# A change to a kernel

A Trainium2 kernel in Tile for eight cores. Each change is traced through the code before it is run; then its result is given, and at the end why.

## The inputs

From the reference program:

~~~python
D_MODEL = 2048
BATCH = 1
SEQ = 512
DEPTH = 1
D_MIX = D_MODEL
CHUNK = 128
SGU_GROUPS = 8
SGU_DIM = (D_MIX // 2) // SGU_GROUPS
SGU_WIDTH = SGU_GROUPS * SGU_DIM
HEAD_DIM = 64
N_Q_HEADS = (D_MIX // 2) // HEAD_DIM
N_KV_HEADS = 2
WINDOW = 128
ATTN_WIDTH = N_Q_HEADS * HEAD_DIM
KV_WIDTH = N_KV_HEADS * HEAD_DIM
IN_WIDTH = 2 * SGU_WIDTH + ATTN_WIDTH + 2 * KV_WIDTH
PEER_HEADS = 8
N_KEYS = 128
N_EXPERTS = N_KEYS * N_KEYS
PEER_TOPK = 16
D_QUERY = 256
EXPERT_BLOCK = 128
EPS = 1e-6
kernel_name = "hybrid_gmlp_swa_sink_peer_block"
_first_inputs = setup_float32
_narrow_inputs = setup_float32
_drawn_inputs = setup_float32
def setup_float32(seed: int = 0) -> dict:
    key = jax.random.key(0)
    ks = jax.random.split(key, 16)
    L = DEPTH
    def nrm(k, shape, scale):
        return jax.random.normal(k, shape, jnp.float32) * scale
    return {
        "x": nrm(ks[0], (BATCH, SEQ, D_MODEL), 1.0),
        "norm1_g": 1.0 + nrm(ks[1], (L, D_MODEL), 0.01),
        "w_in": nrm(ks[2], (L, D_MODEL, IN_WIDTH), D_MODEL ** -0.5),
        "sgu_ln_g": 1.0 + nrm(ks[3], (L, SGU_GROUPS, SGU_DIM), 0.01),
        "sgu_ln_b": nrm(ks[4], (L, SGU_GROUPS, SGU_DIM), 0.01),
        "w_spatial": nrm(ks[5], (L, SGU_GROUPS, CHUNK, CHUNK), CHUNK ** -0.5),
        "b_spatial": 1.0 + nrm(ks[6], (L, SGU_GROUPS, CHUNK), 0.01),
        "attn_sinks": nrm(ks[7], (L, N_Q_HEADS), 0.5),
        "w_out": nrm(ks[8], (L, D_MIX, D_MODEL), D_MIX ** -0.5),
        "norm2_g": 1.0 + nrm(ks[9], (L, D_MODEL), 0.01),
        "w_query": nrm(ks[10], (L, D_MODEL, PEER_HEADS * D_QUERY), D_MODEL ** -0.5),
        "sub_keys": nrm(ks[11], (L, 2, N_KEYS, D_QUERY // 2), (D_QUERY // 2) ** -0.5),
        "expert_down": nrm(ks[12], (L, N_EXPERTS, D_MODEL), D_MODEL ** -0.5),
        "expert_up": nrm(ks[13], (L, N_EXPERTS, D_MODEL), PEER_HEADS ** -0.5),
        "norm_f_g": 1.0 + nrm(ks[14], (D_MODEL,), 0.01),
    }
def setup_float32(seed=0):
    import zlib
    import numpy as np
    out = dict(_first_inputs(seed))
    spreads = {}
    factors = {}
    for name, (base, spread) in spreads.items():
        noise = np.random.default_rng([zlib.crc32(name.encode()), seed]).standard_normal(out[name].shape)
        drawn = base * np.exp(spread * noise) if base else spread * noise
        out[name] = __import__('jax').numpy.asarray(drawn.astype(out[name].dtype))
    for name, factor in factors.items():
        out[name] = (out[name] * factor).astype(out[name].dtype)
    return out
def setup_float32(seed=0):
    out = dict(_narrow_inputs(seed))
    wider = {'norm1_g': 4.32,
     'sgu_ln_g': 7.29,
     'sgu_ln_b': 7.58,
     'b_spatial': 5.83,
     'attn_sinks': 11.51,
     'norm2_g': 3.79,
     'norm_f_g': 6.27}
    for name, times in wider.items():
        mean = out[name].mean()
        out[name] = (mean + times * (out[name] - mean)).astype(out[name].dtype)
    return out
def setup_float32(seed=0):
    import zlib
    import numpy as np
    out = dict(_drawn_inputs(seed))
    spreads = {}
    factors = {}
    for name, (base, spread) in spreads.items():
        noise = np.random.default_rng([zlib.crc32(name.encode()), seed]).standard_normal(out[name].shape)
        drawn = base * np.exp(spread * noise) if base else spread * noise
        out[name] = __import__('jax').numpy.asarray(drawn.astype(out[name].dtype))
    for name, factor in factors.items():
        out[name] = (out[name] * factor).astype(out[name].dtype)
    return out
def setup_inputs():
    return {k: jnp.asarray(v).astype(jnp.bfloat16) for k, v in setup_float32(0).items()}
~~~

## The kernel

This version passes the check below. Parts that the changes do not touch are left out, as marked.

~~~python
from contextlib import ExitStack
import concourse.bass as bass
import concourse.tile as tile
from concourse import mybir
BF = mybir.dt.bfloat16
F32 = mybir.dt.float32
U32 = mybir.dt.uint32
ALU = mybir.AluOpType
ACTF = mybir.ActivationFunctionType
AX = mybir.AxisListType
ALL = ("core_a", "core_b", "hbm")
GROUPS = [list(range(8))]
EPS = 1e-6
NEG = -1e30
MARK = -3e38
ON_PE = (0, 1, 5)
def input_shard_spec():
    return {
        "sgu_ln_g": (None, ALL, None),
        "sgu_ln_b": (None, ALL, None),
        "w_spatial": (None, ALL, None, None),
        "b_spatial": (None, ALL, None),
# ... lines 23 to 29 left out
def kernel(tc, ins, outs):
# ... lines 31 to 39 left out
    es = ExitStack()
    with es:
        order = ExitStack()
        order.enter_context(tc.manual_schedule(engines={mybir.EngineType.PE, mybir.EngineType.DVE,
                                                        mybir.EngineType.Activation}))
        P = es.enter_context(tc.sbuf_pool(name="persist", bufs=1))
        PS = es.enter_context(tc.psum_pool(name="ps", bufs=1))
        def pg(shape=(128, 512), dt=F32, name="pg"):
            return PS.tile(list(shape), dt, name=name, tag="g", bufs=4)
        def pt(shape=(128, 1024), dt=BF, name="pt"):
            return PS.tile(list(shape), dt, name=name, tag="t", bufs=2)
        def pd(shape=(128, 1024), dt=BF, name="pd"):
            return PS.tile(list(shape), dt, name=name, tag="d", bufs=2)
        ident = P.tile([128, 128], BF, name="ident")
        blk1 = P.tile([128, 128], BF, name="blk1")
        half = P.tile([128, 1], F32, name="half")
        dT = [P.tile([128, 16, 128], BF, name=f"dT{i}") for i in range(16)]
        h2T = [P.tile([128, 8, 512], BF, name=f"h2T{d}") for d in range(2)]
        x2 = P.tile([128, 4, 256], BF, name="x2")
        gf = P.tile([128, 256], BF, name="gf")
        skT = P.tile([128, 2, 128], BF, name="skT")
        qTr = P.tile([128, 2, 512], BF, name="qTr")
        rbc2 = P.tile([128, 512], BF, name="rbc2")
        xt = P.tile([128, 4, 256], BF, name="xt")
        xr = P.tile([128, 2, 512], BF, name="xr")
        p1 = ExitStack()
        A = p1.enter_context(tc.sbuf_pool(name="p1", bufs=1))
        gsm = A.tile([16, 128], BF, name="gsm")
        wsp = A.tile([128, 128], BF, name="wsp")
        g2s = A.tile([1, 256], BF, name="g2s")
        bsp = A.tile([1, 128], BF, name="bsp")
        snk = A.tile([128, 2], BF, name="snk")
        lng = A.tile([128, 2, 128], BF, name="lng")
        sk = A.tile([128, 2, 128], BF, name="sk")
        wo = A.tile([128, 16, 256], BF, name="wo")
        xo = A.tile([128, 4, 256], BF, name="xo")
        wq = A.tile([128, 16, 256], BF, name="wq")
        dns = []
        dn_pool = []
        def load_dn():
            i = len(dns)
            if 3 <= i < 6:
                dn = dn_pool[0].tile([128, 2048], BF, name=f"dnx{i}")
            else:
                dn = P.tile([128, 2048], BF, name="dn", tag="dn", bufs=3)
            src = down_d[128 * i:128 * (i + 1), :]
            if i in ON_PE:
                nc.sync.dma_start(out=dn[:], in_=src)
            else:
                for e in range(4):
                    nc.sync.dma_start(out=dn[:, 512 * e:512 * (e + 1)],
                                      in_=src[32 * e:32 * (e + 1)].rearrange("a (g c) -> g a c", g=4))
            dns.append(dn)
        def dp_pe(i, hf):
            tp = pd(name="dp")
            v = dns[i][:].rearrange("e (p k) -> e k p", k=16)
            for k in range(8):
                nc.tensor.transpose(tp[:, 128 * k:128 * (k + 1)], v[:, 8 * hf + k], ident[:])
            return i, hf, tp
        def dp_ev(st, eng="a"):
            i, hf, tp = st
            dst = dT[i][:, 8 * hf:8 * hf + 8, :].rearrange("p k e -> p (k e)")
            if eng == "a":
                nc.scalar.copy(dst, tp[:])
            else:
                nc.vector.tensor_copy(dst, tp[:])
        def dpv(i, hf):
            v = dns[i][:].rearrange("p (e b k) -> p k e b", e=4, k=16)
            nc.vector.transpose(dT[i][:, 8 * hf:8 * hf + 8, :].rearrange("p k (e a) -> p k e a", e=4),
                                v[:, 8 * hf:8 * hf + 8])
        onef = A.tile([128, 128], F32, name="onef")
        oneb = A.tile([128, 128], BF, name="oneb")
        identf = A.tile([128, 128], F32, name="identf")
        mask = A.tile([128, 2, 256], BF, name="mask")
        kz = [A.tile([128, 512], BF, name=f"kz{h}") for h in range(2)]
        io_p = A.tile([128, 128], mybir.dt.int32, name="io_p")
        io_f = A.tile([128, 128], F32, name="io_f")
        g1T = A.tile([128, 16], F32, name="g1T")
        ss = A.tile([128, 4], F32, name="ss")
        rstd = A.tile([128, 4], F32, name="rstd")
        dg = A.tile([128, 4, 128], F32, name="dg")
        rbc1 = A.tile([128, 512], F32, name="rbc1")
        g2T = A.tile([128, 2], F32, name="g2T")
        wspT = A.tile([128, 128], BF, name="wspT")
        snf = A.tile([128, 2], F32, name="snf")
        vk = A.tile([128, 4, 192], BF, name="vk")
        vg = A.tile([128, 4, 128], BF, name="vg")
        qT = A.tile([128, 512], BF, name="qT")
        ut = A.tile([128, 512], BF, name="ut")
        uT = A.tile([128, 512], BF, name="uT")
        mx = A.tile([128, 2, 2, 2], F32, name="mx")
        nmx = A.tile([128, 2, 2, 2], F32, name="nmx")
        esk = A.tile([128, 2, 2, 2], F32, name="esk")
        den = A.tile([128, 2, 2, 2], F32, name="den")
        bst = A.tile([128, 4, 6], F32, name="bst")
        mv = A.tile([128, 4, 2], F32, name="mv")
        rs = A.tile([128, 4], F32, name="rs")
        vr = A.tile([128, 4], F32, name="vr")
        nmr = A.tile([128, 4], F32, name="nmr")
        vn = A.tile([128, 4, 128], BF, name="vn")
        aT = A.tile([128, 512], BF, name="aT")
        p0 = ExitStack()
        A0 = p0.enter_context(tc.sbuf_pool(name="p0", bufs=1))
        xs = [A0.tile([128, 2048], BF, name="xs", tag="xs", bufs=4) for _ in range(4)]
        CH = ((0, 4), (4, 8), (8, 16))
        wi = [A0.tile([128, b - a, 512], BF, name=f"wi{a}") for a, b in CH]
        junk = A0.tile([128, 2048], BF, name="junk")
        xT = A0.tile([128, 16, 512], BF, name="xT")
        w_v = w_in.rearrange("(k p) c -> p k c", p=128)
        nc.scalar.dma_start(out=gsm[:], in_=ins["norm1_g"][0].rearrange("(k p) -> k p", p=128))
        def load_x(T):
            nc.sync.dma_start(out=xs[T][:], in_=x[128 * T:128 * (T + 1), :])
# ... lines 152 to 166 left out
        zero = A.tile([128, 512], BF, name="zero")
# ... lines 168 to 191 left out
        nc.gpsimd.memset(kz[1][:], 0.0)
        nc.gpsimd.iota(io_p[:], pattern=[[1, 128]], base=128, channel_multiplier=-1)
        nc.gpsimd.affine_select(out=wsp[:], in_=wsp[:], compare_op=ALU.is_ge, fill=0.0,
                                base=0, pattern=[[-1, 128]], channel_multiplier=1)
        gfl = ins["norm_f_g"].rearrange("(c n) -> c n", c=8).unsqueeze(1).to_broadcast([8, 16, 256])
        def rsqrt(dst, src, scale):
            nc.gpsimd.tensor_scalar(out=dst, in0=src, scalar1=scale, scalar2=EPS, op0=ALU.mult, op1=ALU.add)
            nc.gpsimd.tensor_tensor(out=dst, in0=dst, in1=half[:, 0:1].to_broadcast([128, dst.shape[-1]]), op=ALU.pow)
        def keep_warm(n, warm=None):
            if warm is None:
                warm = pd((128, 512), F32, name="warm")
            for _ in range(n):
                nc.tensor.matmul(warm[:], zero[:, 0:128], zero[:], start=True, stop=True)
        keep_warm(7)
        smp = pt(name="smp")
        nc.tensor.transpose(smp[:, 0:16], gsm[:], ident[0:16, 0:16])
        nc.vector.tensor_copy(g1T[:], smp[:, 0:16])
        def xpose(T):
            for hf in range(2):
                tp = pt() if hf == 0 else pd()
                for k in range(8):
                    kk = hf * 8 + k
                    nc.tensor.transpose(tp[:, 128 * k:128 * (k + 1)], xs[T][:, 128 * kk:128 * (kk + 1)], ident[:])
                dst = xT[:, hf * 8:hf * 8 + 8, 128 * T:128 * (T + 1)]
                src = tp[:].rearrange("p (k t) -> p k t", k=8)
                nc.vector.tensor_tensor(out=dst, in0=src, op=ALU.mult,
                                        in1=g1T[:, 8 * hf:8 * hf + 8].unsqueeze(2).to_broadcast([128, 8, 128]))
            nc.scalar.activation(out=junk[:], in_=xs[T][:], func=ACTF.Square, accum_out=ss[:, T:T + 1])
# ... lines 220 to 222 left out
        def proj(c, p):
            cs = slice(256 * p, 256 * p + 256)
            for k in range(4):
# ... lines 226 to 229 left out
                for b in range(2):
                    T = 2 * p + b
# ... lines 232 to 262 left out
        def kk_evac(T):
            nc.vector.tensor_scalar(out=vk[:, T, 64:192].rearrange("p (r c) -> p r c", r=2),
                                    in0=zn[T // 2][:, T % 2, 128:192].unsqueeze(1).to_broadcast([128, 2, 64]),
                                    scalar1=rstd[:, T:T + 1], scalar2=None, op0=ALU.mult)
        def vv_evac(T):
            nc.vector.tensor_scalar(out=vk[:, T, 0:64], in0=zn[T // 2][:, T % 2, 192:256], scalar1=rstd[:, T:T + 1],
                                    scalar2=None, op0=ALU.mult)
        def vg_evac(T):
            nc.scalar.activation(out=vg[:, T, :], in_=zn[T // 2][:, T % 2, 0:128], func=ACTF.Gelu, scale=rstd[:, T:T + 1])
        def stats(T):
            nc.vector.bn_stats(out=bst[:, T, :], in_=vg[:, T, :])
            nc.vector.bn_aggr(out=mv[:, T, :], in_=bst[:, T, :])
# ... lines 275 to 311 left out
        aTf = A0.tile([128, 8, 512], BF, name="aTf")
        bTf = A0.tile([128, 8, 512], BF, name="bTf")
        sq8 = A0.tile([8, 512], F32, name="sq8")
# ... lines 315 to 321 left out
        pb = [A0.tile([128, 2, 2, 256], BF, name=f"pb{p}") for p in range(2)]
        scs = []
        for p in range(2):
            for h in range(2):
# ... lines 326 to 328 left out
                for b in range(2):
                    T = 2 * p + b
# ... lines 331 to 347 left out
        bT = A0.tile([128, 512], BF, name="bT")
        def att_den(p):
            nc.vector.tensor_tensor(out=den[:, p], in0=den[:, p], in1=esk[:, p], op=ALU.add)
            nc.vector.reciprocal(den[:, p], den[:, p])
        def scale_probs(p, h, b):
            nc.vector.tensor_scalar(out=pb[p][:, h, b, :], in0=pb[p][:, h, b, :], scalar1=den[:, p, h, b:b + 1],
                                    scalar2=None, op0=ALU.mult)
        def att_norm(p, scale=True):
            tpp = pt((128, 2, 2, 2, 128), name="tpp")
            for h in range(2):
                for b in range(2):
                    if scale:
                        scale_probs(p, h, b)
                    for s in range(2):
                        nc.tensor.transpose(tpp[:, h, b, s, :], pb[p][:, h, b, 128 * s:128 * (s + 1)], ident[:])
            return tpp
        def att_evac(tpp):
            pT = A0.tile([128, 2, 2, 2, 128], BF, name="pT", tag="pT", bufs=2)
            nc.vector.tensor_copy(pT[:, 0], tpp[:, 0])
            nc.scalar.copy(pT[:, 1], tpp[:, 1])
            return pT
        def att_out(p, pT):
            ob = pt((128, 256), F32, name="ob")
            for h in range(2):
                for b in range(2):
                    T = 2 * p + b
                    ss_ = [1] if T == 0 else [0, 1]
                    for s in ss_:
                        nc.tensor.matmul(ob[64 * h:64 * h + 64, 128 * b:128 * (b + 1)], vk[:, T - 1 + s, 0:64],
                                         pT[:, h, b, s, :], start=(s == ss_[0]), stop=(s == 1))
            nc.vector.tensor_copy(bT[:, 256 * p:256 * (p + 1)], ob[:])
# ... lines 379 to 384 left out
        pT0 = A0.tile([128, 2, 2, 2, 128], BF, name="pT", tag="pT", bufs=2)
# ... lines 386 to 401 left out
        cc.wait_inc(cc.sems[1], ib, acquire=[bTf[:]])
        d1 = [dp_pe(1, 0), dp_pe(1, 1)]
        load_dn()
        dp_ev(d1[0])
        dp_ev(d1[1])
        for i in (2, 3, 4):
            dpv(i, 0)
            dpv(i, 1)
        load_dn()
        h2l = A0.tile([128, 2, 512], BF, name="h2l")
        x2q = A0.tile([128, 2, 512], BF, name="x2q")
        ssr = A0.tile([1, 512], F32, name="ssr")
        xps = [pg(name=f"xp{d}") for d in range(2)]
        for d in range(2):
            ds = slice(d, 256, 2)
            for k in range(8):
                nc.tensor.matmul(xps[d][:], wo[:, k, ds], aTf[:, k, :], start=(k == 0), stop=False)
            for T in range(4):
                nc.tensor.matmul(xps[d][:, 128 * T:128 * (T + 1)], xo[:, T, ds], ident[:], start=False, stop=False)
        for d in range(2):
            ds = slice(d, 256, 2)
            for k in range(8):
                nc.tensor.matmul(xps[d][:], wo[:, 8 + k, ds], bTf[:, k, :], start=False, stop=(k == 7))
            nc.vector.tensor_scalar(out=h2l[:, d, :], in0=xps[d][:], scalar1=g2T[:, d:d + 1], scalar2=None, op0=ALU.mult)
            nc.scalar.activation(out=x2q[:, d, :], in_=xps[d][:], func=ACTF.Square)
            ih = cc.remote_dma_broadcast_einops(h2T[d][:].rearrange("p c x -> p (c x)"), h2l[:, d, :],
                                                remote_sem=cc.sems[2 + d], repeat="R (i c) x -> S (R i) (c x)",
                                                sizes=dict(i=16, c=8))
            cc.wait_inc(cc.sems[2 + d], ih, acquire=[h2T[d][:]])
        for d in range(2):
            nc.scalar.copy(xr[:, d, :], xps[d][:])
        ssp = pt((1, 512), F32, name="ssp")
        for d in range(2):
            nc.tensor.matmul(ssp[:], oneb[:, 0:1], x2q[:, d, :], start=(d == 0), stop=(d == 1))
        nc.vector.tensor_copy(ssr[:], ssp[:])
        isq = cc.remote_dma_broadcast_einops(sq8[:], ssr[:], remote_sem=cc.sems[4], repeat="R p x -> S (R p) x")
        cc.wait_inc(cc.sems[4], isq, acquire=[sq8[:]])
        d5 = [dp_pe(5, 0), dp_pe(5, 1)]
        dp_ev(d5[0])
        dp_ev(d5[1])
        for T in range(4):
            xtp = pt((128, 256), name="xtp")
            for d in range(2):
                nc.tensor.transpose(xtp[:, 128 * d:128 * (d + 1)], xr[:, d, 128 * T:128 * (T + 1)], ident[:])
            nc.scalar.copy(xt[:, T, :].rearrange("p (m d) -> p d m", d=2), xtp[:].rearrange("p (d m) -> p d m", d=2))
        for i in (6, 7):
            dpv(i, 0)
            dpv(i, 1)
            load_dn()
        qps = [pg(name=f"qp{s}") for s in range(2)]
        def q_half(d, r0=0, r1=8):
            for r in range(r0, r1):
                for s in range(2):
                    nc.tensor.matmul(qps[s][:], wq[:, 2 * r + d, 128 * s:128 * (s + 1)], h2T[d][:, r, :],
                                     start=(d == 0 and r == 0), stop=(d == 1 and r == 7))
        q_half(0)
        q_half(1, 0, 2)
        r2p = pt((128, 4), F32, name="r2p")
        for T in range(4):
            nc.tensor.matmul(r2p[:, T:T + 1], sq8[:, 128 * T:128 * (T + 1)], onef[0:8, 0:1], start=True, stop=True)
        r2c = A0.tile([128, 4], F32, name="r2c")
        dg2 = A0.tile([128, 4, 128], F32, name="dg2")
        nc.vector.tensor_copy(r2c[:], r2p[:])
        rsqrt(r2c[:], r2c[:], 1.0 / 2048)
        nc.vector.tensor_tensor(out=dg2[:], in0=identf[:].unsqueeze(1).to_broadcast([128, 4, 128]),
                                in1=r2c[:].unsqueeze(2).to_broadcast([128, 4, 128]), op=ALU.mult)
        q_half(1, 2, 8)
        rb2 = pt((128, 512), F32, name="rb2")
        nc.tensor.matmul(rb2[:], onef[:], dg2[:].rearrange("p a b -> p (a b)"), start=True, stop=True)
        nc.scalar.copy(rbc2[:], rb2[:])
        for s in range(2):
            nc.vector.tensor_tensor(out=qTr[:, s, :], in0=qps[s][:], in1=rbc2[:], op=ALU.mult)
        dp0 = pg(name="dpm")
        def down_tile(i, dp):
            for d in range(2):
                for r in range(8):
                    nc.tensor.matmul(dp[:], dT[i][:, 2 * r + d, :], h2T[d][:, r, :],
                                     start=(d == 0 and r == 0), stop=(d == 1 and r == 7))
        down_tile(0, dp0)
        for d in range(2):
            for r in range(8):
                nc.vector.tensor_tensor(out=h2T[d][:, r, :], in0=h2T[d][:, r, :], in1=rbc2[:], op=ALU.mult)
        C1.close()
        order.close()
        es.enter_context(tc.manual_schedule(engines={mybir.EngineType.PE, mybir.EngineType.SP}))
        nc.gpsimd.dma_start(out=gf[:], in_=gfl)
        nc.vector.tensor_scalar(out=io_p[:], in0=io_p[:], scalar1=15, scalar2=None, op0=ALU.bitwise_and)
        nc.vector.tensor_copy(io_f[:], io_p[:])
        nc.vector.tensor_scalar(out=blk1[:], in0=io_f[:], scalar1=0.0, scalar2=None, op0=ALU.is_equal)
        p0.close()
        p1.close()
        B = es.enter_context(tc.sbuf_pool(name="p2", bufs=1))
        gat = B.tile([128, 4, 16, 128], BF, name="gat")
        nc.vector.tensor_tensor(out=dp0[:], in0=dp0[:], in1=rbc2[:], op=ALU.mult)
        nc.scalar.activation(out=gat[:, :, 0, :], in_=dp0[:].rearrange("p (q t) -> p q t", q=4), func=ACTF.Gelu)
        io_j = B.tile([128, 128], F32, name="io_j")
        iota = B.tile([128, 128, 8], BF, name="iota")
        nc.gpsimd.iota(io_j[:], pattern=[[1, 128]], base=0, channel_multiplier=0, allow_small_or_imprecise_dtypes=True)
        nc.gpsimd.tensor_copy(iota[:], io_j[:].unsqueeze(2).to_broadcast([128, 128, 8]))
        io16 = io_j[:, 0:16]
        rcv = [B.tile([16, 8, 48], BF, name=f"rcv{q}") for q in range(4)]
        Gr = [B.tile([128, 8, 16, 16], BF, name=f"Gr{q}") for q in range(4)]
        C2 = ExitStack()
        cc = C2.enter_context(tc.collective(replica_groups=GROUPS, sems=9,
                                            shared_outs=[x2[:]] + [t[:] for t in rcv] + [t[:] for t in Gr]))
        IJWs = []
        def route_p(q):
            rc3 = B.tile([16, 3, 8, 16], BF, name="rc3", tag="rc3", bufs=2)
            nc.vector.tensor_copy(rc3[:], rcv[q][:].rearrange("t r (c k) -> t c r k", c=3))
            ptr = pt((128, 3, 16), name="ptr")
            for c in range(3):
                nc.tensor.transpose(ptr[:, c, :], rc3[:, c].rearrange("t r k -> t (r k)"), ident[0:16, 0:16])
            IJW = B.tile([128, 3, 16], BF, name="IJW", tag="IJW", bufs=4)
            nc.vector.tensor_copy(IJW[:], ptr[:])
            IJWs.append(IJW)
        Gss = {}
        def route_g(q, tb):
            IJW = IJWs[q]
            if tb == 0:
                Gss[q] = B.tile([128, 8, 16, 16], BF, name="Gs", tag="Gs", bufs=2)
            Gs = Gss[q]
            oA = B.tile([128, 128, 8], BF, name="oA", tag="oA", bufs=2)
            oB = B.tile([128, 128, 8], BF, name="oB", tag="oB", bufs=2)
            def bc(c):
                return IJW[:, c, 8 * tb:8 * tb + 8].unsqueeze(1).to_broadcast([128, 128, 8])
            nc.vector.tensor_tensor(out=oB[:], in0=iota[:], in1=bc(1), op=ALU.is_equal)
            nc.vector.tensor_tensor(out=oA[:], in0=iota[:], in1=bc(0), op=ALU.is_equal)
            nc.vector.tensor_tensor(out=oA[:], in0=oA[:], in1=bc(2), op=ALU.mult)
            for t4 in range(2):
                gp = pt((128, 512), F32, name="gp")
                for u in range(4):
                    nc.tensor.matmul(gp[:, 128 * u:128 * (u + 1)], oB[:, :, 4 * t4 + u], oA[:, :, 4 * t4 + u],
                                     start=True, stop=True)
                t0 = 8 * tb + 4 * t4
                nc.scalar.copy(Gs[:, :, :, t0:t0 + 4].rearrange("p s i t -> p t (s i)"),
                               gp[:].rearrange("p (t e) -> p t e", t=4))
            if tb == 0:
                return
            ig = cc.remote_dma_broadcast_einops(Gr[q][:].rearrange("p r i t -> p r (i t)"),
                                                Gs[:].rearrange("p s i t -> p s (i t)"),
                                                remote_sem=cc.sems[4 + q], rearrange="R p S x -> S p R x")
            cc.wait_inc(cc.sems[4 + q], ig, acquire=[Gr[q][:]])
        ix2 = cc.remote_dma_broadcast_einops(x2[:].rearrange("p q n -> p (q n)"), xt[:].rearrange("p q n -> p (q n)"),
                                             remote_sem=cc.sems[8], rearrange="R (S i) x -> S (R i) x", sizes=dict(i=16))
        cc.wait_inc(cc.sems[8], ix2, acquire=[x2[:]])
        ssb = B.tile([128, 4, 256], F32, name="ssb")
        for q in range(4):
            rsp = pt((128, 256), F32, name="rsp")
            for s in range(2):
                nc.tensor.matmul(rsp[:, 128 * s:128 * (s + 1)], qTr[:, s, 128 * q:128 * (q + 1)], skT[:, s, :],
                                 start=True, stop=True)
            nc.scalar.copy(ssb[:, q, :], rsp[:])
        def expand(i):
            while len(dns) <= i:
                load_dn()
            dpv(i, 0)
            dpv(i, 1)
        for q in range(4):
            if q in (2, 3):
                expand(6 + q)
            v = B.tile([128, 2, 16], F32, name="v", tag="v", bufs=2)
            ix = B.tile([128, 2, 16], U32, name="ix", tag="ix", bufs=2)
            ixf = B.tile([128, 2, 16], F32, name="ixf", tag="ixf", bufs=2)
            for s in range(2):
                sv = ssb[:, q, 128 * s:128 * (s + 1)]
                wk = B.tile([128, 128], F32, name="wk", tag="wk", bufs=2)
                nc.vector.max(out=v[:, s, 0:8], in_=sv)
                nc.vector.max_index(out=ix[:, s, 0:8], in_max=v[:, s, 0:8], in_values=sv)
                nc.vector.match_replace(out=wk[:], in_to_replace=v[:, s, 0:8], in_values=sv, imm_value=MARK)
                nc.vector.max(out=v[:, s, 8:16], in_=wk[:])
                nc.vector.max_index(out=ix[:, s, 8:16], in_max=v[:, s, 8:16], in_values=wk[:])
            nc.vector.tensor_copy(ixf[:], ix[:])
            cd = B.tile([128, 16, 16], F32, name="cd", tag="cd", bufs=2)
            cw = B.tile([128, 256], F32, name="cw", tag="cw", bufs=1)
            nc.vector.tensor_tensor(out=cd[:], in0=v[:, 0, :].unsqueeze(2).to_broadcast([128, 16, 16]),
                                    in1=v[:, 1, :].unsqueeze(1).to_broadcast([128, 16, 16]), op=ALU.add)
            cdf = cd[:].rearrange("p a b -> p (a b)")
            tv = B.tile([128, 16], F32, name="tv", tag="tv", bufs=2)
            ti = B.tile([128, 16], U32, name="ti", tag="ti", bufs=2)
            nc.vector.max(out=tv[:, 0:8], in_=cdf)
            nc.vector.max_index(out=ti[:, 0:8], in_max=tv[:, 0:8], in_values=cdf)
            nc.vector.match_replace(out=cw[:], in_to_replace=tv[:, 0:8], in_values=cdf, imm_value=MARK)
            nc.vector.max(out=tv[:, 8:16], in_=cw[:])
            nc.vector.max_index(out=ti[:, 8:16], in_max=tv[:, 8:16], in_values=cw[:])
            ab = B.tile([128, 2, 16], U32, name="ab", tag="ab", bufs=2)
            abf = B.tile([128, 2, 16], F32, name="abf", tag="abf", bufs=2)
            nc.vector.tensor_scalar(out=ab[:, 0, :], in0=ti[:], scalar1=4, scalar2=None, op0=ALU.logical_shift_right)
            nc.vector.tensor_scalar(out=ab[:, 1, :], in0=ti[:], scalar1=15, scalar2=None, op0=ALU.bitwise_and)
            nc.vector.tensor_copy(abf[:], ab[:])
            pk = B.tile([128, 3, 16], BF, name="pk", tag="pk", bufs=2)
            ef = B.tile([128, 2, 16], F32, name="ef", tag="ef", bufs=2)
            for s in range(2):
                oh = B.tile([128, 16, 16], F32, name="oh", tag="oh", bufs=1)
                nc.vector.tensor_tensor(out=oh[:], in0=abf[:, s, :].unsqueeze(2).to_broadcast([128, 16, 16]),
                                        in1=io16.unsqueeze(1).to_broadcast([128, 16, 16]), op=ALU.is_equal)
                nc.vector.tensor_tensor(out=oh[:], in0=oh[:], in1=ixf[:, s, :].unsqueeze(1).to_broadcast([128, 16, 16]),
                                        op=ALU.mult)
                nc.vector.tensor_reduce(out=ef[:, s, :], in_=oh[:], axis=AX.X, op=ALU.add)
            nc.vector.tensor_copy(pk[:, 0:2, :], ef[:])
            nm = B.tile([128, 1], F32, name="nm", tag="nm", bufs=2)
            zs = B.tile([128, 1], F32, name="zs", tag="zs", bufs=2)
            nc.vector.tensor_scalar(out=nm[:], in0=tv[:, 0:1], scalar1=-1.0, scalar2=None, op0=ALU.mult)
            nc.scalar.activation(out=tv[:], in_=tv[:], func=ACTF.Exp, bias=nm[:], accum_out=zs[:])
            nc.vector.reciprocal(zs[:], zs[:])
            nc.vector.tensor_scalar(out=pk[:, 2, :], in0=tv[:], scalar1=zs[:], scalar2=None, op0=ALU.mult)
            iq = cc.remote_dma_broadcast_einops(rcv[q][:], pk[:].rearrange("p a b -> p (a b)"), remote_sem=cc.sems[q],
                                                rearrange="R (S i) x -> S i R x", sizes=dict(i=16))
            cc.wait_inc(cc.sems[q], iq, acquire=[rcv[q][:]])
        up = [B.tile([128, 2048], BF, name=f"up{i}") for i in range(8)]
        up = [u[:] for u in up] + [dT[i][:].rearrange("p k e -> p (k e)") for i in range(8)]
        def load_up(i):
            nc.sync.dma_start(out=up[i], in_=up_d[128 * i:128 * (i + 1), :])
        for i in range(16):
            if i in (5, 6, 8, 9):
                route_p((5, 6, 8, 9).index(i))
            if 7 <= i < 15:
                route_g((i - 7) // 2, (i - 7) % 2)
            if i > 0:
                dp = pg(name="dpm")
                down_tile(i, dp)
                nc.scalar.activation(out=gat[:, :, i, :], in_=dp[:].rearrange("p (q t) -> p q t", q=4), func=ACTF.Gelu)
            if 4 <= i < 10:
                expand(i + 6)
            if i >= 4:
                load_up(i - 4)
            if i >= 12:
                load_up(i)
        C2.close()
        for q in range(4):
            for i0, i1 in ((0, 8), (8, 12), (12, 15), (15, 16)) if q == 0 else ((0, 16),):
                gv = gat[:, q, i0:i1].rearrange("p i (r t) -> p i r t", r=8)
                nc.vector.tensor_tensor(out=gv, in0=gv, in1=Gr[q][:, :, i0:i1].rearrange("p r i t -> p i r t"), op=ALU.mult)
        y2 = B.tile([128, 4, 256], BF, name="y2")
        epst = B.tile([128, 1], F32, name="epst")
        nc.gpsimd.memset(epst[:], EPS)
        def gemm_up(q, banks, ns, i0, i1):
            for i in range(i0, i1):
                for n in ns:
                    nc.tensor.matmul(banks[n][:], gat[:, q, i, :], up[i][:, 512 * n:512 * (n + 1)],
                                     start=(i == 0), stop=(i == 15))
        def reduce_out(q, banks, ns):
            ys = dT[8 + q][:].rearrange("p k e -> p (k e)")
            for n in ns:
                if n % 2 == 0:
                    nc.vector.tensor_copy(ys[:, 512 * n:512 * (n + 1)], banks[n][:])
                else:
                    nc.scalar.copy(ys[:, 512 * n:512 * (n + 1)], banks[n][:])
            c0, c1 = 512 * ns[0], 512 * (ns[-1] + 1)
            pr = slice(c0 // 16, c1 // 16)
            nch = (c1 - c0) // 256
            with tc.collective(replica_groups=GROUPS, shared_outs=[y2[:]], shared_ins=[ys[:, c0:c1]], sems=1) as cc:
                inc = cc.remote_dma_broadcast_einops(y2[pr, q, :], ys[:, c0:c1], remote_sem=cc.sems[0],
                                                     reduce="R (S i) (c n) -> S (c i) n", op=ALU.add,
                                                     sizes=dict(i=16, c=nch))
                cc.wait_inc(cc.sems[0], inc, acquire=[y2[pr, q, :]], acquire_for_writing=[ys[:, c0:c1]])
        def finish_tile(q, sb):
            fg = dT[12 + q][:].rearrange("p k e -> p (k e)")
            x3 = B.tile([128, 256], F32, name="x3", tag="x3", bufs=2)
            s3 = B.tile([128, 1], F32, name="s3", tag="s3", bufs=2)
            s3b = B.tile([128, 1], BF, name="s3b", tag="s3b", bufs=2)
            jk3 = B.tile([128, 256], BF, name="jk3", tag="jk3", bufs=2)
            fo = B.tile([128, 256], BF, name="fo", tag="fo", bufs=2)
# ... lines 664 to 667 left out
            nc.tensor.matmul(sb, blk1[:], s3b[:], start=True, stop=True)
            nc.scalar.activation(out=s3[:], in_=sb, func=ACTF.Sqrt, scale=1.0 / 2048, bias=epst[:])
            nc.vector.reciprocal(s3[:], s3[:])
            nc.vector.scalar_tensor_tensor(out=fo[:], in0=x3[:], scalar=s3[:], in1=gf[:], op0=ALU.mult, op1=ALU.mult)
            with tc.collective(replica_groups=GROUPS, shared_outs=[fg], sems=1) as cc:
                inc = cc.remote_dma_broadcast_einops(fg, fo[:], remote_sem=cc.sems[0],
# ... lines 674 to 676 left out
        def banks_for(q):
            return [pg(name="yb") if q % 2 == 0 else (pt if n % 2 == 0 else pd)((128, 512), F32, name="yb2")
                    for n in range(4)]
        bk = banks_for(0)
        gemm_up(0, bk, range(4), 0, 16)
        reduce_out(0, bk, range(4))
        for q in (1, 2):
            prev, bk = bk, banks_for(q)
            gemm_up(q, bk, range(4), 0, 10)
            finish_tile(q - 1, prev[0][:, 0:1])
            gemm_up(q, bk, range(4), 10, 16)
            reduce_out(q, bk, range(4))
        prev, bk = bk, banks_for(3)
        gemm_up(3, bk, range(2), 0, 16)
        reduce_out(3, bk, range(2))
        gemm_up(3, bk, range(2, 4), 0, 3)
        finish_tile(2, prev[0][:, 0:1])
        gemm_up(3, bk, range(2, 4), 3, 16)
# ... lines 695 to 697 left out
~~~

## The check

Each version is built for the chip and then run in the instruction-level simulator with its race detector on. The run must end, and the outputs must be finite and agree with the reference within bounds. A version can fail by a data race, a semaphore race, a deadlock, NaN or inf, wrong values, a read of memory that it has not written, or a refusal by the build. The simulator fills memory that was never written with NaN and refuses most reads of bytes that still belong to an earlier tile. Tile gives a tile its slot at its first write; tiles of one tag take their slots in the order in which the code first writes them, while other ready work may be reordered; a deadlock over slots is found when the kernel is built.

## Change 1, to the kernel above

~~~diff
--- before.py
+++ after.py
@@ -114,7 +114,7 @@
         kz = [A.tile([128, 512], BF, name=f"kz{h}") for h in range(2)]
         io_p = A.tile([128, 128], mybir.dt.int32, name="io_p")
         io_f = A.tile([128, 128], F32, name="io_f")
-        g1T = A.tile([128, 16], F32, name="g1T")
+        g1T = A.tile([128, 16], BF, name="g1T")
         ss = A.tile([128, 4], F32, name="ss")
         rstd = A.tile([128, 4], F32, name="rstd")
         dg = A.tile([128, 4, 128], F32, name="dg")
@@ -202,6 +202,9 @@
                 warm = pd((128, 512), F32, name="warm")
             for _ in range(n):
                 nc.tensor.matmul(warm[:], zero[:, 0:128], zero[:], start=True, stop=True)
+        nc.vector.tensor_scalar(out=io_p[:], in0=io_p[:], scalar1=15, scalar2=None, op0=ALU.bitwise_and)
+        nc.vector.tensor_copy(io_f[:], io_p[:])
+        nc.vector.tensor_scalar(out=blk1[:], in0=io_f[:], scalar1=0.0, scalar2=None, op0=ALU.is_equal)
         keep_warm(7)
         smp = pt(name="smp")
         nc.tensor.transpose(smp[:, 0:16], gsm[:], ident[0:16, 0:16])
@@ -408,6 +411,7 @@
             dpv(i, 0)
             dpv(i, 1)
         load_dn()
+        load_dn()
         h2l = A0.tile([128, 2, 512], BF, name="h2l")
         x2q = A0.tile([128, 2, 512], BF, name="x2q")
         ssr = A0.tile([1, 512], F32, name="ssr")
@@ -423,6 +427,7 @@
             for k in range(8):
                 nc.tensor.matmul(xps[d][:], wo[:, 8 + k, ds], bTf[:, k, :], start=False, stop=(k == 7))
             nc.vector.tensor_scalar(out=h2l[:, d, :], in0=xps[d][:], scalar1=g2T[:, d:d + 1], scalar2=None, op0=ALU.mult)
+            dpv(6, d)
             nc.scalar.activation(out=x2q[:, d, :], in_=xps[d][:], func=ACTF.Square)
             ih = cc.remote_dma_broadcast_einops(h2T[d][:].rearrange("p c x -> p (c x)"), h2l[:, d, :],
                                                 remote_sem=cc.sems[2 + d], repeat="R (i c) x -> S (R i) (c x)",
@@ -430,13 +435,14 @@
             cc.wait_inc(cc.sems[2 + d], ih, acquire=[h2T[d][:]])
         for d in range(2):
             nc.scalar.copy(xr[:, d, :], xps[d][:])
+        load_dn()
+        d5 = [dp_pe(5, 0), dp_pe(5, 1)]
         ssp = pt((1, 512), F32, name="ssp")
         for d in range(2):
             nc.tensor.matmul(ssp[:], oneb[:, 0:1], x2q[:, d, :], start=(d == 0), stop=(d == 1))
         nc.vector.tensor_copy(ssr[:], ssp[:])
         isq = cc.remote_dma_broadcast_einops(sq8[:], ssr[:], remote_sem=cc.sems[4], repeat="R p x -> S (R p) x")
         cc.wait_inc(cc.sems[4], isq, acquire=[sq8[:]])
-        d5 = [dp_pe(5, 0), dp_pe(5, 1)]
         dp_ev(d5[0])
         dp_ev(d5[1])
         for T in range(4):
@@ -444,7 +450,7 @@
             for d in range(2):
                 nc.tensor.transpose(xtp[:, 128 * d:128 * (d + 1)], xr[:, d, 128 * T:128 * (T + 1)], ident[:])
             nc.scalar.copy(xt[:, T, :].rearrange("p (m d) -> p d m", d=2), xtp[:].rearrange("p (d m) -> p d m", d=2))
-        for i in (6, 7):
+        for i in (7, 8):
             dpv(i, 0)
             dpv(i, 1)
             load_dn()
@@ -472,8 +478,10 @@
         for s in range(2):
             nc.vector.tensor_tensor(out=qTr[:, s, :], in0=qps[s][:], in1=rbc2[:], op=ALU.mult)
         dp0 = pg(name="dpm")
-        def down_tile(i, dp):
+        def down_tile(i, dp, mid=None):
             for d in range(2):
+                if d == 1 and mid is not None:
+                    mid()
                 for r in range(8):
                     nc.tensor.matmul(dp[:], dT[i][:, 2 * r + d, :], h2T[d][:, r, :],
                                      start=(d == 0 and r == 0), stop=(d == 1 and r == 7))
@@ -483,11 +491,8 @@
                 nc.vector.tensor_tensor(out=h2T[d][:, r, :], in0=h2T[d][:, r, :], in1=rbc2[:], op=ALU.mult)
         C1.close()
         order.close()
-        es.enter_context(tc.manual_schedule(engines={mybir.EngineType.PE, mybir.EngineType.SP}))
+        es.enter_context(tc.manual_schedule(engines={mybir.EngineType.PE, mybir.EngineType.DVE, mybir.EngineType.SP}))
         nc.gpsimd.dma_start(out=gf[:], in_=gfl)
-        nc.vector.tensor_scalar(out=io_p[:], in0=io_p[:], scalar1=15, scalar2=None, op0=ALU.bitwise_and)
-        nc.vector.tensor_copy(io_f[:], io_p[:])
-        nc.vector.tensor_scalar(out=blk1[:], in0=io_f[:], scalar1=0.0, scalar2=None, op0=ALU.is_equal)
         p0.close()
         p1.close()
         B = es.enter_context(tc.sbuf_pool(name="p2", bufs=1))
@@ -504,29 +509,32 @@
         C2 = ExitStack()
         cc = C2.enter_context(tc.collective(replica_groups=GROUPS, sems=9,
                                             shared_outs=[x2[:]] + [t[:] for t in rcv] + [t[:] for t in Gr]))
-        IJWs = []
-        def route_p(q):
-            rc3 = B.tile([16, 3, 8, 16], BF, name="rc3", tag="rc3", bufs=2)
+        rc3s, IJWs, ohs, Gss = {}, {}, {}, {}
+        def route_c(q):
+            rc3 = rc3s[q] = B.tile([16, 3, 8, 16], BF, name="rc3", tag="rc3", bufs=2)
             nc.vector.tensor_copy(rc3[:], rcv[q][:].rearrange("t r (c k) -> t c r k", c=3))
-            ptr = pt((128, 3, 16), name="ptr")
-            for c in range(3):
-                nc.tensor.transpose(ptr[:, c, :], rc3[:, c].rearrange("t r k -> t (r k)"), ident[0:16, 0:16])
-            IJW = B.tile([128, 3, 16], BF, name="IJW", tag="IJW", bufs=4)
-            nc.vector.tensor_copy(IJW[:], ptr[:])
-            IJWs.append(IJW)
-        Gss = {}
+        def route_p(*qs):
+            for q in qs:
+                ptr = pt((128, 3, 16), name="ptr")
+                for c in range(3):
+                    nc.tensor.transpose(ptr[:, c, :], rc3s[q][:, c].rearrange("t r k -> t (r k)"), ident[0:16, 0:16])
+                IJW = IJWs[q] = B.tile([128, 3, 16], BF, name="IJW", tag="IJW", bufs=4)
+                nc.scalar.copy(IJW[:], ptr[:])
+        def route_o(q, tb):
+            IJW = IJWs[q]
+            oA = B.tile([128, 128, 8], BF, name="oA", tag="oA", bufs=2)
+            oB = B.tile([128, 128, 8], BF, name="oB", tag="oB", bufs=2)
+            ohs[q, tb] = oA, oB
+            def bc(c):
+                return IJW[:, c, 8 * tb:8 * tb + 8].unsqueeze(1).to_broadcast([128, 128, 8])
+            nc.vector.tensor_tensor(out=oA[:], in0=iota[:], in1=bc(0), op=ALU.is_equal)
+            nc.vector.tensor_tensor(out=oB[:], in0=iota[:], in1=bc(1), op=ALU.is_equal)
+            nc.vector.tensor_tensor(out=oA[:], in0=oA[:], in1=bc(2), op=ALU.mult)
         def route_g(q, tb):
-            IJW = IJWs[q]
             if tb == 0:
                 Gss[q] = B.tile([128, 8, 16, 16], BF, name="Gs", tag="Gs", bufs=2)
             Gs = Gss[q]
-            oA = B.tile([128, 128, 8], BF, name="oA", tag="oA", bufs=2)
-            oB = B.tile([128, 128, 8], BF, name="oB", tag="oB", bufs=2)
-            def bc(c):
-                return IJW[:, c, 8 * tb:8 * tb + 8].unsqueeze(1).to_broadcast([128, 128, 8])
-            nc.vector.tensor_tensor(out=oB[:], in0=iota[:], in1=bc(1), op=ALU.is_equal)
-            nc.vector.tensor_tensor(out=oA[:], in0=iota[:], in1=bc(0), op=ALU.is_equal)
-            nc.vector.tensor_tensor(out=oA[:], in0=oA[:], in1=bc(2), op=ALU.mult)
+            oA, oB = ohs[q, tb]
             for t4 in range(2):
                 gp = pt((128, 512), F32, name="gp")
                 for u in range(4):
@@ -551,14 +559,7 @@
                 nc.tensor.matmul(rsp[:, 128 * s:128 * (s + 1)], qTr[:, s, 128 * q:128 * (q + 1)], skT[:, s, :],
                                  start=True, stop=True)
             nc.scalar.copy(ssb[:, q, :], rsp[:])
-        def expand(i):
-            while len(dns) <= i:
-                load_dn()
-            dpv(i, 0)
-            dpv(i, 1)
-        for q in range(4):
-            if q in (2, 3):
-                expand(6 + q)
+        def topk(q):
             v = B.tile([128, 2, 16], F32, name="v", tag="v", bufs=2)
             ix = B.tile([128, 2, 16], U32, name="ix", tag="ix", bufs=2)
             ixf = B.tile([128, 2, 16], F32, name="ixf", tag="ixf", bufs=2)
@@ -566,71 +567,111 @@
                 sv = ssb[:, q, 128 * s:128 * (s + 1)]
                 wk = B.tile([128, 128], F32, name="wk", tag="wk", bufs=2)
                 nc.vector.max(out=v[:, s, 0:8], in_=sv)
+                yield
                 nc.vector.max_index(out=ix[:, s, 0:8], in_max=v[:, s, 0:8], in_values=sv)
+                yield
                 nc.vector.match_replace(out=wk[:], in_to_replace=v[:, s, 0:8], in_values=sv, imm_value=MARK)
+                yield
                 nc.vector.max(out=v[:, s, 8:16], in_=wk[:])
+                yield
                 nc.vector.max_index(out=ix[:, s, 8:16], in_max=v[:, s, 8:16], in_values=wk[:])
+                yield
             nc.vector.tensor_copy(ixf[:], ix[:])
+            yield
             cd = B.tile([128, 16, 16], F32, name="cd", tag="cd", bufs=2)
-            cw = B.tile([128, 256], F32, name="cw", tag="cw", bufs=1)
+            cw = B.tile([128, 256], F32, name="cw", tag="oh", bufs=2)
             nc.vector.tensor_tensor(out=cd[:], in0=v[:, 0, :].unsqueeze(2).to_broadcast([128, 16, 16]),
                                     in1=v[:, 1, :].unsqueeze(1).to_broadcast([128, 16, 16]), op=ALU.add)
             cdf = cd[:].rearrange("p a b -> p (a b)")
             tv = B.tile([128, 16], F32, name="tv", tag="tv", bufs=2)
             ti = B.tile([128, 16], U32, name="ti", tag="ti", bufs=2)
             nc.vector.max(out=tv[:, 0:8], in_=cdf)
+            yield
             nc.vector.max_index(out=ti[:, 0:8], in_max=tv[:, 0:8], in_values=cdf)
+            yield
             nc.vector.match_replace(out=cw[:], in_to_replace=tv[:, 0:8], in_values=cdf, imm_value=MARK)
+            yield
             nc.vector.max(out=tv[:, 8:16], in_=cw[:])
+            yield
             nc.vector.max_index(out=ti[:, 8:16], in_max=tv[:, 8:16], in_values=cw[:])
+            yield
             ab = B.tile([128, 2, 16], U32, name="ab", tag="ab", bufs=2)
             abf = B.tile([128, 2, 16], F32, name="abf", tag="abf", bufs=2)
             nc.vector.tensor_scalar(out=ab[:, 0, :], in0=ti[:], scalar1=4, scalar2=None, op0=ALU.logical_shift_right)
+            yield
             nc.vector.tensor_scalar(out=ab[:, 1, :], in0=ti[:], scalar1=15, scalar2=None, op0=ALU.bitwise_and)
+            yield
             nc.vector.tensor_copy(abf[:], ab[:])
+            yield
             pk = B.tile([128, 3, 16], BF, name="pk", tag="pk", bufs=2)
             ef = B.tile([128, 2, 16], F32, name="ef", tag="ef", bufs=2)
             for s in range(2):
-                oh = B.tile([128, 16, 16], F32, name="oh", tag="oh", bufs=1)
+                oh = B.tile([128, 16, 16], F32, name="oh", tag="oh", bufs=2)
                 nc.vector.tensor_tensor(out=oh[:], in0=abf[:, s, :].unsqueeze(2).to_broadcast([128, 16, 16]),
                                         in1=io16.unsqueeze(1).to_broadcast([128, 16, 16]), op=ALU.is_equal)
                 nc.vector.tensor_tensor(out=oh[:], in0=oh[:], in1=ixf[:, s, :].unsqueeze(1).to_broadcast([128, 16, 16]),
                                         op=ALU.mult)
+                yield
                 nc.vector.tensor_reduce(out=ef[:, s, :], in_=oh[:], axis=AX.X, op=ALU.add)
+                yield
             nc.vector.tensor_copy(pk[:, 0:2, :], ef[:])
+            yield
             nm = B.tile([128, 1], F32, name="nm", tag="nm", bufs=2)
             zs = B.tile([128, 1], F32, name="zs", tag="zs", bufs=2)
             nc.vector.tensor_scalar(out=nm[:], in0=tv[:, 0:1], scalar1=-1.0, scalar2=None, op0=ALU.mult)
+            yield
             nc.scalar.activation(out=tv[:], in_=tv[:], func=ACTF.Exp, bias=nm[:], accum_out=zs[:])
             nc.vector.reciprocal(zs[:], zs[:])
+            yield
             nc.vector.tensor_scalar(out=pk[:, 2, :], in0=tv[:], scalar1=zs[:], scalar2=None, op0=ALU.mult)
+            yield
             iq = cc.remote_dma_broadcast_einops(rcv[q][:], pk[:].rearrange("p a b -> p (a b)"), remote_sem=cc.sems[q],
                                                 rearrange="R (S i) x -> S i R x", sizes=dict(i=16))
             cc.wait_inc(cc.sems[q], iq, acquire=[rcv[q][:]])
+        def zipped(*gens):
+            gens = list(gens)
+            while gens:
+                gens = [g for g in gens if next(g, 1) is None]
+        def expand(i):
+            while len(dns) < min(16, i + 3):
+                load_dn()
+            dpv(i, 0)
+            dpv(i, 1)
         up = [B.tile([128, 2048], BF, name=f"up{i}") for i in range(8)]
         up = [u[:] for u in up] + [dT[i][:].rearrange("p k e -> p (k e)") for i in range(8)]
         def load_up(i):
             nc.sync.dma_start(out=up[i], in_=up_d[128 * i:128 * (i + 1), :])
-        for i in range(16):
-            if i in (5, 6, 8, 9):
-                route_p((5, 6, 8, 9).index(i))
-            if 7 <= i < 15:
-                route_g((i - 7) // 2, (i - 7) % 2)
-            if i > 0:
-                dp = pg(name="dpm")
-                down_tile(i, dp)
-                nc.scalar.activation(out=gat[:, :, i, :], in_=dp[:].rearrange("p (q t) -> p q t", q=4), func=ACTF.Gelu)
-            if 4 <= i < 10:
-                expand(i + 6)
-            if i >= 4:
-                load_up(i - 4)
-            if i >= 12:
-                load_up(i)
-        C2.close()
-        for q in range(4):
-            for i0, i1 in ((0, 8), (8, 12), (12, 15), (15, 16)) if q == 0 else ((0, 16),):
-                gv = gat[:, q, i0:i1].rearrange("p i (r t) -> p i r t", r=8)
-                nc.vector.tensor_tensor(out=gv, in0=gv, in1=Gr[q][:, :, i0:i1].rearrange("p r i t -> p i r t"), op=ALU.mult)
+        def gate(q, i0, i1):
+            gv = gat[:, q, i0:i1].rearrange("p i (r t) -> p i r t", r=8)
+            nc.vector.tensor_tensor(out=gv, in0=gv, in1=Gr[q][:, :, i0:i1].rearrange("p r i t -> p i r t"), op=ALU.mult)
+        zipped(topk(0), topk(1))
+        expand(9)
+        zipped(topk(2), topk(3))
+        route_c(0)
+        route_c(1)
+        for i in range(1, 16):
+            dp = pg(name="dpm")
+            if i == 7:
+                expand(10)
+            if i == 10:
+                route_c(2)
+                route_c(3)
+            if 8 <= i < 13:
+                expand(i + 3)
+            if i >= 9:
+                route_o((i - 9) // 2, (i - 9) % 2)
+            if i >= 10:
+                route_g((i - 10) // 2, (i - 10) % 2)
+            down_tile(i, dp, (lambda: route_p(0, 1)) if i == 8 else (lambda: route_p(2, 3)) if i == 11 else None)
+            nc.scalar.activation(out=gat[:, :, i, :], in_=dp[:].rearrange("p (q t) -> p q t", q=4), func=ACTF.Gelu)
+            if i >= 8:
+                load_up(2 * (i - 8))
+                load_up(2 * (i - 8) + 1)
+            if i == 14:
+                gate(0, 0, 8)
+                gate(0, 8, 12)
+        gate(0, 12, 15)
+        gate(0, 15, 16)
         y2 = B.tile([128, 4, 256], BF, name="y2")
         epst = B.tile([128, 1], F32, name="epst")
         nc.gpsimd.memset(epst[:], EPS)
@@ -678,7 +719,15 @@
             return [pg(name="yb") if q % 2 == 0 else (pt if n % 2 == 0 else pd)((128, 512), F32, name="yb2")
                     for n in range(4)]
         bk = banks_for(0)
-        gemm_up(0, bk, range(4), 0, 16)
+        gemm_up(0, bk, range(4), 0, 1)
+        route_o(3, 1)
+        route_g(3, 0)
+        gemm_up(0, bk, range(4), 1, 3)
+        route_g(3, 1)
+        C2.close()
+        for q in range(1, 4):
+            gate(q, 0, 16)
+        gemm_up(0, bk, range(4), 3, 16)
         reduce_out(0, bk, range(4))
         for q in (1, 2):
             prev, bk = bk, banks_for(q)
~~~

### Trace

**1. The hunks, in diff order.**
- `g1T` becomes bf16 [128,16] in pool `p1`.
- The three DVE ops making `blk1` from `io_p`/`io_f` move from the end of phase 1 to before `keep_warm(7)`.
- One more `load_dn()` after `dpv(4)` (tag `dn`, 3 slots).
- `dpv(6, d)` enters the `xps` loop.
- The `d5` transposes (tag `d`) move before `ssp`, with a new `load_dn()` ahead of them; the later loop covers tiles 7, 8.
- `down_tile` gains `mid`.
- The second `manual_schedule` adds DVE.
- Routing splits into `route_c`, `route_p`, `route_o`, `route_g` (tags `rc3`, `IJW`, `oA`, `oB`, `Gs`, `t`).
- `topk` becomes a generator; `cw` joins tag `oh`, 2 slots.
- The main loop, `load_up`, `expand` and `gate` are rescheduled; `C2.close()` moves into the first `gemm_up`.

**2. `g1T`.** The writer is `nc.vector.tensor_copy(g1T[:], smp[:, 0:16])`, from a bf16 transpose of bf16 `gsm`, so the values are exact in bf16. The visible reader is `in1=g1T[...]` of a `tensor_tensor` whose `in0` is PSUM: one PSUM input, one SBUF input. Legal, with unchanged numbers.

**3. `blk1`.** Does the mask run before its source exists? `nc.gpsimd.iota(io_p[:], ... base=128, channel_multiplier=-1)` stands earlier in the code, so Tile makes the DVE op wait for it. `blk1` lies in `persist`. Could a later reader want raw `io_p`? The printed code has none; lines 275 to 311 and others are left out and carry no weight here. The value (128+j−p)&15 == 0 is the same.

**4. `dn` slots.** The hidden lines fix how many tiles are loaded before `d1`. Take 6 (tiles 0 to 5; 3 to 5 come from `dn_pool`). Tile 6 loads after `d1` into the slot of 0, then 7 and 8 into the slots of 1 and 2. Tile 1 has been transposed by `d1` and tile 2 by `dpv(2, ·)`, so both are free. The load after `xr` is tile 9, in the slot of 6, and `dpv(6,0)`, `dpv(6,1)` precede it. The loop loads 10 after `dpv(7)` and 11 after `dpv(8)`.
With 5 earlier loads everything is one later: `dns[8]` still exists before `dpv(8)`, and `dns[5]` is loaded before `d5`. With 7, tile 9 stands in the code before `dpv(6)`. Is that a cycle? That load is on SP, which the first manual schedule does not hold, so it can wait for the release while DVE proceeds; nothing `dpv(6)` needs depends on it. No count leads to a cycle.

**5. `expand` under ordered SP and DVE.** `while len(dns) < min(16, i + 3)` loads up to tile i+2, whose slot belonged to tile i−1. `expand(10)` loads 12 (slot of 9, already expanded); `expand(11)` at i=8 loads 13 (slot of 10, expanded at i=7); `expand(13)` loads 15. Coverage of `dT`: 0 and 1 before, 2 to 4, 5 by `d5`, 6, 7, 8, then 9 between the topk pairs, 10 at i=7, and 11 to 15 at i=8 to 12. Each precedes its `down_tile`.

**6. `d5` and tag `d`.** The two new tiles need the slots of `d1`, and `dp_ev(d1[0])`, `dp_ev(d1[1])` are earlier in ACT order. `ssp` is tag `t`, so no bank is shared.

**7. `zipped` and slots.** `next(g, 1) is None` keeps a yielding generator and drops a finished one. Both run in lockstep, tile q=0 before q=1. `wk`: A and B are written by `match_replace`, both are read through `max_index`, and only then are C and D written. Could `cw` and `oh` collide in two slots? Order: cw0, cw1, oh0, oh1, oh0', oh1'. cw0's last read is `max_index(ti[:, 8:16])`, before oh0's write; oh0's last read is `tensor_reduce`, one yield before oh0'. Shapes are both 1024 bytes per partition, and two one-slot tags became one two-slot tag, so space is level.
`pk` for q=2 waits for the send of q=0, which was issued when the first pair ended. `Exp` writes `tv` and `zs` before the reciprocal in code, so the cross-engine wait follows.

**8. Routing indices.** `route_c(0)`, `route_c(1)` fill both `rc3` slots. `route_p(0, 1)` reads them at i=8; `route_c(2)`, `route_c(3)` at i=10 reuse them; `route_p(2, 3)` runs at i=11. `route_o` number k runs at i=9+k, first k=0 with `IJWs[0]` made at i=8; k=4 (q=2) is at i=13, after i=11. `route_g` number k runs at i=10+k. Slot of `oA` k comes from k−2, consumed at i=8+k, one trip earlier. Last: `route_o(3, 1)` is k=7 and needs k=5, read by `route_g(2, 1)` at i=15. It closes.

**9. `mid` inside an accumulation.** At i=8 the group in `dp` has run d=0 when the transposes into `ptr` are issued. By the Trainium skill's page on PSUM, a starting matmul clears written-bits across its own bank and quadrants only. `dp` is tag `g`, `ptr` tag `t`; live tiles hold separate banks, so the group continues intact. The same holds for `gp` between pieces of `gemm_up(0, ...)`, which keep i=0 as start and i=15 as stop over ranges 0–1, 1–3, 3–16. ACT copying `ptr` into `IJW` reads bf16 PSUM, which the same page allows.

**10. Cross-engine cycles.** PE at i=8 waits for `rc3` 0 and 1, hence for every core's topk. Those need `ssb`, from PE matmuls before the loop, and SP loads whose slots are free. DVE at i=10 waits for `rcv[2]`, `rcv[3]`, sent after the second topk pair. DVE at i=14 runs `gate(0, 0, 8)`, waiting for `Gr[0]`: every core sends it in `route_g(0, 1)` at i=11, needing `route_o(0, 1)` of i=10. `gate(0, 15, 16)` needs `down_tile(15)`, preceded on PE by `route_g(2, 1)`, whose masks DVE made at i=14. `route_o(3, 1)` follows on DVE, and PE needs it only after `gemm_up(0, bk, range(4), 1, 3)`. All waits point backwards.

**11. `Gr` read before `C2.close()`.** Is the remote data ordered? `cc.wait_inc(cc.sems[4 + q], ig, acquire=[Gr[q][:]])` precedes `gate(0, ...)`. `rcv[q]` is already read inside the collective on the same form of acquire. Gates for q=1 to 3 follow the close. Each semaphore still has one send and one wait.

**12. `load_up`.** Trips 8 to 15 load 0 to 15. Tile 8 lands in `dT[0]` at i=12 and tile 15 in `dT[7]` at i=15, all after their `down_tile`.

**13. Tail with ordered DVE.** `finish_tile` is partly left out. Its call for q−1 stands after `reduce_out(q-1)` on every core, so its wait on `y2` is met without later DVE work. `banks_for(0)` needs four `g` slots, freed by the `Gelu` of the last `dp` tiles.

**14. Weighing.** No fault was found. The riskiest new access is `gate(0, 0, 8)` on `Gr[0]` inside the open collective; the line that closes it is `cc.wait_inc(cc.sems[4 + q], ig, acquire=[Gr[q][:]])`. What remains is unseen: other uses of `io_p` or `g1T`. A pass is forecast.

Verdict before the run: it passes the check (chance of passing: 85 in 100).

### Result

The version passed the check.

## Why change 1 passed

A near version deadlocked:

~~~text
concourse.bass_interp.DeadlockException: Deadlock detected!
Tile dn_848 (needed by I-849, InstDMACopy from kernel.py::90) is waiting for a slot of tag 'dn' (without tag= or offset=, a tile's tag is its name) of pool 'persist' (bufs=3); all of that tag's slots are held by dn_730, dn_792, dn_841.
Tile cw_1028 (needed by I-1036, InstMatchReplace from kernel.py::592) is waiting for a slot of tag 'cw' (without tag= or offset=, a tile's tag is its name) of pool 'p2' (bufs=1); all of that tag's slots are held by cw_1022.
If the tiles on a line above must be live at the same time, raise bufs= for their tag or give some of them another tag.
[cut]
~~~

From that version to this one:

~~~diff
--- before.py
+++ after.py
@@ -580,5 +580,5 @@
             yield
             cd = B.tile([128, 16, 16], F32, name="cd", tag="cd", bufs=2)
-            cw = B.tile([128, 256], F32, name="cw", tag="cw", bufs=1)
+            cw = B.tile([128, 256], F32, name="cw", tag="oh", bufs=2)
             nc.vector.tensor_tensor(out=cd[:], in0=v[:, 0, :].unsqueeze(2).to_broadcast([128, 16, 16]),
                                     in1=v[:, 1, :].unsqueeze(1).to_broadcast([128, 16, 16]), op=ALU.add)
@@ -607,5 +607,5 @@
             ef = B.tile([128, 2, 16], F32, name="ef", tag="ef", bufs=2)
             for s in range(2):
-                oh = B.tile([128, 16, 16], F32, name="oh", tag="oh", bufs=1)
+                oh = B.tile([128, 16, 16], F32, name="oh", tag="oh", bufs=2)
                 nc.vector.tensor_tensor(out=oh[:], in0=abf[:, s, :].unsqueeze(2).to_broadcast([128, 16, 16]),
                                         in1=io16.unsqueeze(1).to_broadcast([128, 16, 16]), op=ALU.is_equal)
~~~

The easiest place to break is `zipped(topk(0), topk(1))`. It alternates the two routings at each `yield`, while the second `manual_schedule` now holds DVE to program order. So `cw` of q=1 is first written by `match_replace` one instruction after `cw` of q=0, before q=0 reads its own with `nc.vector.max(out=tv[:, 8:16], in_=cw[:])` and the `max_index` after it.

With one slot, q=1's write waits for reads that stand behind it on DVE. The near version's message says this: `cw_1028`, needed by I-1036 `InstMatchReplace`, waits for the slot held by `cw_1022`. Its `oh` with `bufs=1` has the same shape: q=1's compare precedes q=0's `tensor_reduce`; the run stopped before showing that (not run). The `dn_848` line is likely a consequence: a `dpv` that would free a `dn` slot stands behind the stuck instruction.

`tag="oh", bufs=2` on both tiles keeps it right. First writes run cw0, cw1, oh0, oh1, oh0', oh1', and each tile's last reader precedes the write two places later. Space is unchanged: two slots of 1024 bytes per partition.

Before the change one slot sufficed because each q's `topk` code was written whole before the next, and DVE was not among the ordered engines. The rule, that a slot's releasing reader must not stand behind its waiter on an ordered engine, comes from the code and the message.

On a chip. No chip run of this version is shown, and a pass in the simulator leaves that open.

The trace in hindsight. The forecast was right, and step 7 decided it: it listed the first writes of the shared `oh` tag and found each last reader ahead of the reuse, which is exactly what the near version lacked. One detail of step 5 fails: `expand(10)` loads tile 12 only if at most six tiles were loaded before `d1`. By the order of its ids `dn_848` is the last load of the loop over 7 and 8, and with six it would wait only for `dpv(8, ·)`, which stands ahead of the stuck instruction; so at least seven were loaded, and tile 12 is already in `dns` by then. Recounted: `expand` loads up to tile i+2, `route_o` number k runs at trip 9+k and `route_g` number k at 10+k, and `cw` and `oh` each take 1024 bytes. Step 4 rested on a guessed number of loads in left-out lines, and step 13 on the partly left-out `finish_tile`; the pass settles both for the simulator. Step 14 named `gate(0, 0, 8)` as riskiest, while the near run broke at `cw`.

To carry over. When two copies of a code sequence are interleaved on an engine held to program order, list the first write and last read of every tile in both copies. Where the second copy is written before the first copy's last read on that same engine, the tag needs two slots, or one of the tiles another tag.
